# A change to a kernel

A Trainium2 kernel in raw Bass. Each change is traced through the code before it is run; then its result is given, and at the end why.

## The inputs

From the reference program:

~~~python
D_MODEL = 1024
BATCH = 1
SEQ = 512
DEPTH = 1
CHUNK = 64
N_LEFT_CHUNKS = 8
BAND = (N_LEFT_CHUNKS + 1) * CHUNK
D_MIX = D_MODEL
D_ATTN = D_MIX // 2
HEAD_DIM = 64
N_HEADS = D_ATTN // HEAD_DIM
D_POOL = D_MIX - D_ATTN
POOL_WINDOWS = (2, 4, 8, 16)
N_POOL_GROUPS = len(POOL_WINDOWS)
POOL_GROUP_DIM = D_POOL // N_POOL_GROUPS
REL_CLIP = 128
N_REL = 2 * REL_CLIP + 1
D_FF = 2816
D_IN = 3 * D_ATTN + D_POOL
EPS = 1e-6
NEG_INF = -1e30
N_DIFF_HEADS = 4
DIFF_HEAD_DIM = 64
DIFF_V_DIM = 2 * DIFF_HEAD_DIM
DIFF_WIDTH = N_DIFF_HEADS * DIFF_V_DIM
N_MLSTM_HEADS = 4
MLSTM_QK_DIM = 64
MLSTM_V_DIM = 128
MLSTM_WIDTH = N_MLSTM_HEADS * MLSTM_V_DIM
MIX_WIDTH = DIFF_WIDTH + MLSTM_WIDTH
CONV_WIDTH = 4
Q_BLOCK = 128
D_FF_2 = 4 * D_MODEL
ROPE_THETA = 10000.0
IN_WIDTH = sum(IN_SIZES)
IN_OFFSETS = tuple(int(o) for o in np.cumsum(IN_SIZES)[:-1])
CONV_CH = 2 * N_MLSTM_HEADS * MLSTM_QK_DIM
_drawn_inputs = setup_inputs
def setup_inputs(seed=0):
    out = dict(first_inputs(seed))
    for name, value in second_inputs(seed + 1).items():
        if name != "x":
            out[name + "_2"] = value
    return out
def setup_inputs(seed=0):
    import zlib
    import numpy as np
    out = dict(_drawn_inputs(seed))
    spreads = {}
    factors = {'q_norm': 4.405, 'k_norm': 4.821, 'conv_b_2': 8.0, 'b_igate_2': 8.0, 'lambda_k2_2': 6.17}
    for name, (base, spread) in spreads.items():
        noise = np.random.default_rng([zlib.crc32(name.encode()), seed]).standard_normal(out[name].shape)
        drawn = base * np.exp(spread * noise) if base else spread * noise
        out[name] = __import__('jax').numpy.asarray(drawn.astype(out[name].dtype))
    for name, factor in factors.items():
        out[name] = (out[name] * factor).astype(out[name].dtype)
    return out
~~~

## The kernel

This version passes the check below. Parts that the changes do not touch are left out, as marked.

~~~python
from contextlib import ExitStack
import numpy as np
import concourse.bass as bass
from concourse import mybir
ALU = mybir.AluOpType
ACT = mybir.ActivationFunctionType
F32 = mybir.dt.float32
F32R = mybir.dt.float32r
P = 128
S = 512
TT = S // P
D = 1024
# ... lines 13 to 15 left out
N_REL, REL_ROW = 257, 384
# ... lines 17 to 19 left out
HEADS = 8
DH = 4
MH = 4
# ... lines 23 to 27 left out
RING = 4
BANKS = 4
# ... lines 30 to 75 left out
RES, NRES = numbered([
# ... lines 77 to 94 left out
def build(nc, t):
    with ExitStack() as ctx:
        def sb(name, shape, dt=F32, stack=ctx):
            return stack.enter_context(nc.sbuf_tensor(name, shape, dt))
        def sem(name):
            return ctx.enter_context(nc.semaphore(name))
# ... lines 101 to 124 left out
        head_std = sb("head_std", [P, TT * 2 * HEADS])
        head_rstd = sb("head_rstd", [P, TT * 2 * HEADS])
# ... lines 127 to 136 left out
        far = sb("far", [HEADS, 1])
# ... lines 138 to 146 left out
        rel_rows = sb("rel_rows", [HEADS, N_REL])
        rel_back = sb("rel_back", [HEADS, REL_ROW])
# ... lines 149 to 157 left out
        with ExitStack() as s:
# ... lines 159 to 164 left out
            with ExitStack() as s2:
# ... lines 166 to 168 left out
                a_min = sb("a_min", [P, 4 * HEADS], F32, s2)
                a_sum = sb("a_sum", [P, 4 * HEADS], F32, s2)
                a_rec = sb("a_rec", [P, 4 * HEADS], F32, s2)
        with ExitStack() as s:
# ... lines 173 to 186 left out
            with ExitStack() as s2:
# ... lines 188 to 194 left out
                c_acc = sb("c_acc", [P, 4, S], F32, s2)
# ... lines 196 to 239 left out
        KEY_TILES = ((0, 64), (64, 0))
        def m_keys(h):
            return part[1][:, 8 + h, :]
        def m_queries(h):
            return part[1][:, h, :]
# ... lines 245 to 254 left out
        def d_key(h, c):
            return d_place(D_KEY, h, c)
        def d_key_low(h, c):
            return d_place(D_KEY_LOW, h, c)
# ... lines 259 to 264 stand in the diff
        def weight_of(u):
            return over[2][:, 8 + u % WSLOTS, 0:S - u % TT * P]
        def num_bank(h, j):
            return (6, 7, 1)[(2 * h + j // 2) % 3]
# ... lines 269 to 275 left out
        consts_made = sem("consts_made")
# ... lines 277 to 280 left out
        stat_ready, std_ready, rcol_ready, recip_ready = sem("stat_ready"), sem("std_ready"), sem("rcol_ready"), sem("recip_ready")
        bc_ready, rstd_ready = sem("bc_ready"), sem("rstd_ready")
# ... lines 283 to 376 left out
        rel_pad_dram = nc.dram_tensor("rel_padded_rows", [HEADS, REL_ROW], F32).ap()
        rel_rep_dram = nc.dram_tensor("rel_repeated_rows", [P, HEADS * REL_ROW], F32).ap()
# ... lines 379 to 381 left out
        y_hi, y_lo, h_rows_hi, h_rows_lo = sem("head_sq_hi"), sem("head_sq_lo"), sem("head_rows_hi"), sem("head_rows_lo")
        e_rturned, e_rows_hi, e_rows_lo = sem("d_rstd_turned"), sem("d_rows_hi"), sem("d_rows_lo")
        select_made, select4_made = sem("head_select_made"), sem("select4_made")
# ... lines 385 to 391 stand in the diff
            "gate_abs", "gate_exp", "gate_ln", "gate_rows_ready", "gate_turned", "gate_cols_ready"))
        rope_in_sem = sem("rope_tables_in")
        rows_filled = sem("rows_filled")
# ... lines 395 to 404 stand in the diff
        low_logits, f_scaled = sem("gate_low_logits_copied"), sem("gate_logits_scaled")
        e_query_hi, e_query_lo, e_key_hi, e_key_lo, e_padded = (sem("d_" + n) for n in (
            "query_hi", "query_lo", "key_hi", "key_lo", "key_pads_zero"))
        m_bc, m_score, m_diag, m_exp, m_prod, m_pv, m_floor, m_nsq, m_ncp, m_var, m_std, m_scaled, m_turned, m_norm, m_hi, m_lo = (
            sem("m_" + n) for n in ("rows_spread", "scores_ready", "diag_ready", "exp_ready", "weights_ready", "values_added", "floor_ready", "num_sq_ready",
                                    "num_copied", "variance_ready", "std_ready", "num_scaled", "num_turned",
                                    "normed", "normed_hi", "normed_lo"))
        block = ctx.enter_context(nc.Block())
        @block.sync
        def _(sp):
            sp.dma_start(const[:, 0:P], t["const"][:, 0:P]).then_inc(ident_in, 16)
            for c in range(4):
                cols = slice(2 * P * c, 2 * P * (c + 1))
# ... lines 418 to 466 left out
            sp.wait_ge(e_biased, 8 * DH)
# ... lines 468 to 483 left out
        def _(act):
# ... lines 485 to 505 left out
            def load_smalls(n):
# ... lines 507 to 511 left out
                if n == 1:
                    act.wait_ge(rel_stored, 16)
                    one = rel_pad_dram[0:1, 0:1].copy()
                    act.dma_start(rel_rep_dram, bass.AP(one.tensor, one.offset, [[0, P], [1, HEADS * REL_ROW]])).then_inc(rel_repeated, 16)
            def split_hi(b, it=None, step=0):
# ... lines 517 to 527 left out
                for piece in block_parts(b, it):
                    last = act.copy(piece(w_high[b % RING]), piece(w_raw[b % RING]))
                last.then_inc(w_hi, 1)
            def residual(sqk, n, g, dst):
                act.activation(dst[:, n, :], x[:, n, :], ACT.Identity, scale=gains[:, g, n:n + 1]).then_inc(xt_hi, 1)
                if sqk is not None:
                    square(sqk + n, x[:, n, :])
            def square(i, src, scale=1.0):
                if i >= 2:
                    act.wait_ge(sq_added, i - 1)
                act.activation(sq[:, i % 2, :], src, ACT.Square, scale=scale).then_inc(sq_ready, 1)
            def norm_std(name):
                if name == "f1":
                    act.wait_ge(token_sq, TOKEN_SQ["input"] + TT)
                    act.activation(std_col[:, 0:TT], pre_ss[:], ACT.Sqrt, bias=eps_col[:]).then_inc(std_ready, 1)
                    return
                act.wait_ge(stat_ready, NORM[name] + 1)
                act.activation(std_col[:, 0:TT], bank[4][:, 0:TT], ACT.Sqrt, scale=1.0 / D, bias=eps_col[:]).then_inc(std_ready, 1)
            def norm_copy(name, dst, extra=0):
                act.wait_ge(bc_ready, SPREAD[name] + 1 + extra)
                act.copy(dst[:], bank[5][:]).then_inc(rstd_ready, 1)
# ... lines 549 to 587 left out
            def head(name):
                def run():
                    if name != "f1":
# ... lines 591 to 597 stand in the diff
                act.wait_ge(x_turned, X_TURNED["input"] + n + 1)
                act.activation(part[0][:, n, :], x_bank(n)[:], ACT.Identity, scale=gains[:, 0, n:n + 1]).then_inc(xt_hi, 1)
                if n == 1:
                    split_hi(0)
            split_hi(1)
            for t_ in range(TT):
                act.wait_ge(token_sq, TOKEN_SQ["input"] + t_)
                act.activation(square_row, x_tok[:, t_, :], ACT.Square, scale=float(D) ** -0.5,
# ... lines 606 to 610 left out
            def ffn(f, hid):
# ... lines 612 to 614 left out
                def each(n):
# ... lines 616 to 622 left out
                    else:
                        act.activation(x[:, n, :], y_tmp[:, n % 2, :], ACT.Identity, scale=gains[:, 3, n:n + 1]).then_inc(x_new, 1)
# ... lines 625 to 630 left out
            def bias_load(h):
                if h >= 4:
                    act.wait_ge(a_biased, 2 * TT * (h // 2 - 1))
                for row0, width in ((0, 192), (64, 256)):
                    at = REL_ROW * h + P - 1 - row0
                    first = rel_rep_dram[row0:row0 + 1, at:at + 1].copy()
                    skew = bass.AP(first.tensor, first.offset, [[HEADS * REL_ROW - 1, 64], [1, width]])
# ... lines 638 to 660 left out
            act.activation(head_sq[0:2 * HEADS, 0, :], bank[4][0:2 * HEADS, :], ACT.Sqrt, scale=1.0 / 64,
                           bias=eps_col[0:2 * HEADS, :]).then_inc(h_std, 1)
# ... lines 663 to 665 left out
            act.copy(head_rows[0:2 * HEADS, :], head_sq[0:2 * HEADS, 1, :]).then_inc(h_rows_hi, 1)
            split_hi(BLK["v"] + 2 + AHEAD)
            split_hi(BLK["v"] + 3 + AHEAD)
            def a_expo(u):
# ... lines 670 to 673 left out
                act.activation(a_prob(u)[:, 0:n], a_s[:, u % 2, 0:n], ACT.Exp, scale=-1.0,
                               bias=a_min[:, u:u + 1], accum_out=a_sum[:, u:u + 1]).then_inc(a_exp, 1)
# ... lines 676 to 681 left out
            def d_keep_turned(w):
                h, q = divmod(w, TT)
                act.wait_ge(e_turned, w + 1)
                if h >= 2:
                    act.wait_ge(e_out, h - 1)
                act.copy(plain_unit(h % 2, q),
                         bank[6 + w % 2][:, 0:(q + 1) * P].rearrange("p (k n) -> p k n", n=P)).then_inc(e_kept, 1)
# ... lines 689 to 694 stand in the diff
            for w in range(2 * HEADS):
                p, q = divmod(w, TT)
                for c in range(2):
                    a_expo(2 * w + c)
                    if c == 0 and w >= 2:
                        a_turned_even(w - 2)
                if w in (5, 6, 9, 10):
                    bias_load(2 * p + q + 1)
                if w in (10, 14):
                    a_pair_hi((w - 10) // TT)
                if w in (5, 8, 12):
                    pooled_hi((5, 8, 12).index(w))
                if w in (1, 4, 8, 12):
                    split_hi(BLK["u"] + (1, 4, 8, 12).index(w) + AHEAD)
            def pool_out_hi(j):
                g = 3 - j
                act.wait_ge(acc_ready, RES["poolw"] + j + 1)
                act.activation(part[1][:, 4 + j, :], pool_bank(j)[:], ACT.Identity, scale=pool_gain[:, g:g + 1]).then_inc(ev_hi, 1)
            pooled_hi(3)
            a_turned_even(2 * HEADS - 2)
            pool_out_hi(0)
            a_turned_even(2 * HEADS - 1)
            a_pair_hi(2)
            pool_out_hi(1)
# ... lines 719 to 727 left out
            def x_copy(g):
                t_, half = divmod(g, 2)
                act.wait_ge(x_turned, X_TURNED["m2"] + g + 1)
                act.activation(x_turn[:, t_, half * S:(half + 1) * S], bank[4 + half][:], ACT.Identity,
                               scale=r_col[:, t_:t_ + 1]).then_inc(x_kept, 1)
# ... lines 733 to 740 left out
            for row, place in ((0, 64), (2, 96)):
                last = act.copy(scan[:, row, :], bank[RES["gate"] % BANKS][place:place + MH, :])
            last.then_inc(low_logits, 1)
            norm_std("m2")
            act.wait_ge(rcol_ready, 1)
            act.activation(std_col[:, TT:2 * TT], r_col[:, 3 * TT:4 * TT], ACT.Sqrt, scale=1.0 / D, bias=eps_col[:]).then_inc(std_ready, 1)
# ... lines 747 to 750 left out
            act.activation(scan[:, 2, 0:S], scan[:, 2, 0:S], ACT.Exp, scale=-1.0).then_inc(g_exp, 1)
            act.wait_ge(g_exp, 1)
            act.activation(scan[:, 2, 0:S], scan[:, 2, 0:S], ACT.Ln, bias=1.0).then_inc(g_ln, 1)
            def rope_in(i):
# ... lines 755 to 757 left out
                act.activation(rope_y[:, i % 4, :], bank[(RES["dqk"] + i) % BANKS][:], ACT.Copy,
                               scale=-0.125 if i < 4 else 1.0).then_inc(acc_free, 1)
            def d_query_hi(h):
                act.wait_ge(r_full, h + 1)
                for c in range(2):
                    last = act.copy(d_query(h, c)[HOME[c], :], over[1][HOME[c], h, :])
                last.then_inc(e_query_hi, 1)
            def d_key_hi(h):
# ... lines 766 to 768 left out
                if h == 3:
                    act.wait_ge(e_query_lo, DH)
                for c in range(2):
                    act.copy(d_key(h, c)[HOME[c], :], over[1][HOME[c], 4 + h, :])
                    last = act.copy(d_key(h, c)[OTHER[c], :], over[1][HOME[c], 4 + h, :])
                last.then_inc(e_key_hi, 1)
# ... lines 775 to 791 left out
            for i in range(TT):
                act.wait_ge(acc_ready, RES["dv"] + i + 1)
                act.activation(over[2][:, i, :], bank[(RES["dv"] + i) % BANKS][:], ACT.Identity,
                               scale=r_col[:, TT + i:TT + i + 1]).then_inc(acc_free, 1)
            def d_expo(u):
                n = (u // 2 % TT + 1) * P
                act.wait_ge(e_biased, u + 1)
                if u >= 6:
                    act.wait_ge(e_turned, u // 2 - 2)
                act.activation(d_p[:, u % 6, 0:n], d_s[:, u % 2, 0:n], ACT.Exp, scale=-1.0,
                               bias=d_min[:, u:u + 1], accum_out=d_sum[:, u:u + 1]).then_inc(e_exp, 1)
            def d_square(h):
                act.wait_ge(e_out, h + 1)
                if h >= 2:
                    act.wait_ge(e_stat, h - 1)
                act.activation(sq[:, h % 2, :], bank[h % 2][:], ACT.Square).then_inc(e_sq, 1)
                act.copy(o_diff[:, h, :], bank[h % 2][:]).then_inc(e_copied, 1)
            def value_raw(k):
                act.wait_ge(acc_ready, RES["mv"] + k + 1)
                act.activation(mv_raw[:, k, :], bank[3][:], ACT.Identity, scale=r_col[:, TT + k:TT + k + 1]).then_inc(acc_free, 1)
            def m_expo(u):
                h, k = divmod(u, TT)
                act.wait_ge(m_diag, h + 1)
                if u >= 3:
                    act.wait_ge(m_prod, u - 2)
                last = act.activation(m_e[:, u % 3, 0:P], m_dm[:, h % 2, k, :], ACT.Exp, bias=a_col[:, k, h:h + 1])
# ... lines 818 to 835 stand in the diff
                act.wait_ge(acc_free, RES["mv"] + k + 1)
                act.copy(mv_plain[:, k, :, 0:P], mv_raw[:, k, :].rearrange("p (h c) -> p h c", h=MH)).then_inc(mv_ready, 1)
            act.wait_ge(x_spilled, 16 * TT)
            for w in range(4 * DH + 8):
                if w in (0, 2, 4, 6, 8):
                    split_hi(BLK["mqk"] + w // 2 + AHEAD)
                if w in (11, 13, 15, 19):
                    value_raw((11, 13, 15, 19).index(w))
                if w < 4 * DH:
# ... lines 845 to 847 left out
                    split_hi(BLK["mv"] + 3)
                if 2 <= w < 4 * DH + 2:
                    d_keep_turned(w - 2)
# ... lines 851 to 858 stand in the diff
                    split_hi(BLK["mo"])
                if w == 21:
                    split_hi(BLK["mo"] + 1)
# ... lines 862 to 867 left out
            def m_squares(h, half):
                act.wait_ge(m_ncp, 2 * h + half + 1)
                for j in (2 * half, 2 * half + 1):
# ... lines 871 to 873 left out
                    act.activation(m_sqs[:, i % 8, :], m_num[:, h, half, j % 2 * MV:j % 2 * MV + P], ACT.Square, scale=float(P) ** -0.5,
                                   accum_out=m_ss[:, i:i + 1]).then_inc(m_nsq, 1)
            def gate_tanh(i):
                act.wait_ge(acc_free, RES["mo"] + i + 1)
                act.activation(gate_o[:, i, :], gate_o[:, i, :], ACT.Tanh, scale=0.5).then_inc(mo_tanh, 1)
            def d_normed_hi(h):
                act.wait_ge(e_full, h + 1)
                act.copy(part[1][:, 4 + h, :], d_full[:, h % 2, :]).then_inc(e_hi, 1)
            for u in range(MH * TT + 5):
                if u + 1 < MH * TT:
# ... lines 884 to 892 stand in the diff
                if u in (2, 6, 9, 12, 15):
                    split_hi(BLK["mo"] + 2 + (2, 6, 9, 12, 15).index(u))
                if u in (7, 9, 11, 13):
# ... lines 896 to 901 left out
            act.activation(m_dn[:], m_dn[:], ACT.Sqrt).then_inc(m_std, 1)
            for h in range(MH):
                act.wait_ge(m_norm, h + 1)
                act.activation(part[0][:, h, :], m_full[:, h % 2, :], ACT.Identity, scale=mlstm_gain[:, h:h + 1]).then_inc(m_hi, 1)
# ... lines 906 to 909 left out
            def mix_square(c, t_):
# ... lines 911 to 913 left out
                act.activation(sq[:, t_ % 2, :], out2_bank(c, t_)[:], ACT.Square, scale=float(D) ** -0.5,
                               accum_out=mix_ss[:, c, t_:t_ + 1]).then_inc(token_sq, 1)
            def mix_deviation(t_):
                act.wait_ge(token_sq, TOKEN_SQ["mix"] + TT + t_ + 1)
                act.wait_ge(q_ready, 1)
                act.activation(mix_std[:, t_:t_ + 1], mix_ss[:, 1, t_:t_ + 1], ACT.Sqrt, bias=mix_ss[:, 0, t_:t_ + 1]).then_inc(token_std, 1)
            def mix_hi(t_):
                for i, n in enumerate(F3_ORDER):
# ... lines 922 to 925 left out
                    act.activation(f3_in(n)[0][:, t_ * P:(t_ + 1) * P], turn_bank(t_, n),
                                   ACT.Identity, scale=gains[:, 5, n:n + 1]).then_inc(xt_hi, 1)
            def x_square(t_):
                act.wait_ge(x_new, X_NEW["post"] + t_ + 1)
                act.wait_ge(token_sq, TOKEN_SQ["x"] + t_)
                act.activation(square_row, x_rows[:, t_, :], ACT.Square, scale=float(D) ** -0.5,
# ... lines 932 to 960 left out
            def out_square(c, t_):
                act.wait_ge(o_sum, TT * c + t_ + 1)
                act.wait_ge(token_sq, TOKEN_SQ["out"] + max(TT * c + t_ - 1, 0))
                act.activation(sq[:, t_ % 2, :], f3_half(t_, c), ACT.Square, scale=float(D) ** -0.5,
# ... lines 965 to 973 left out
            for t_ in range(TT):
                out_square(1, t_)
                act.wait_ge(token_sq, TOKEN_SQ["out"] + TT + t_ + 1)
                act.activation(out_std[:, t_:t_ + 1], out_ss[:, 1, t_:t_ + 1], ACT.Sqrt, scale=pre_q[:, 1, t_:t_ + 1],
                               bias=out_ss[:, 0, t_:t_ + 1]).then_inc(token_std, 1)
        @block.vector
        def _(dve):
            chained = [0]
            def link(ins):
                chained[0] += 1
                ins.then_inc(v1, 1)
                dve.wait_ge(v1, chained[0])
            def split_lo(b, it=None, step=0):
# ... lines 987 to 993 left out
                for n, piece in enumerate(block_parts(b, it)):
                    low = gate_low(n) if beside else piece(w_low[b % RING])
                    last = dve.tensor_tensor(low, piece(w_raw[b % RING]), piece(w_high[b % RING]).bitcast(F32), ALU.subtract)
                last.then_inc(w_lo, 1)
# ... lines 998 to 1004 left out
            def norm(name):
                dve.wait_ge(std_ready, SPREAD[name] + 1)
                if SPREAD[name] > 0:
                    dve.wait_ge(bc_ready, SPREAD[name])
                dve.reciprocal(r_col[:, 0:TT], std_col[:, 0:TT]).then_inc(recip_ready, 1)
                if name == "f1":
                    split_lo(3)
                dve.wait_ge(rstd_ready, SPREAD[name] + 1)
# ... lines 1013 to 1062 left out
            def add_half(n, acc):
                dve.scalar_tensor_tensor(x[:, n, :], acc[:], 0.5, x[:, n, :], ALU.mult, ALU.add).then_inc(acc_free, 1)
            def x_keep(n):
# ... lines 1066 to 1071 stand in the diff
                                         ALU.mult, ALU.subtract).then_inc(xt_lo, 1)
                if n == 1:
                    split_lo(0)
# ... lines 1075 to 1080 left out
            def pad_rows():
# ... lines 1082 to 1086 left out
                last = rel_rows[:, N_REL - 1:N_REL].copy()
                backwards = bass.AP(last.tensor, last.offset, [list(last.ap[0]), [-1, N_REL]])
# ... lines 1089 to 1093 left out
            def small_products():
                dve.wait_ge(small_in, 16 * len(SMALL))
                for i in range(2):
                    last = dve.tensor_tensor(lam_pr[0:64, i:i + 1], lam_in[0:64, 2 * i:2 * i + 1],
                                             lam_in[0:64, 2 * i + 1:2 * i + 2], ALU.mult)
                last.then_inc(lam_made, 1)
# ... lines 1100 to 1148 left out
            dve.reciprocal(head_sq[0:2 * HEADS, 1, :], head_sq[0:2 * HEADS, 0, :]).then_inc(h_rec, 1)
            split_lo(BLK["v"] + 1 + AHEAD)
            dve.wait_ge(h_rows_hi, 1)
            dve.tensor_tensor(head_rows[32:32 + 2 * HEADS, :], head_sq[0:2 * HEADS, 1, :], head_rows[0:2 * HEADS, :].bitcast(F32),
# ... lines 1153 to 1162 left out
            def a_min_of(u):
# ... lines 1164 to 1170 left out
                dve.tensor_tensor_reduce(out=a_s[:, u % 2, 0:n], in0=bank[4 + u % 2][:, 0:n],
                                         in1=bias[:, h % 4, S - n:S], scale=1.0, scalar=3e38, op0=ALU.add,
                                         op1=ALU.min, accum_out=a_min[:, u:u + 1]).then_inc(a_biased, 1)
# ... lines 1174 to 1182 stand in the diff
                if p >= 1:
                    dve.wait_ge(a_weighed, 8 * (p - 1) + 2 * q + 2)
                dve.tensor_copy(plain_unit(1, q), bank[7][:, 0:(q + 1) * P].rearrange("p (k n) -> p k n", n=P)).then_inc(a_tlo, 1)
# ... lines 1186 to 1196 left out
            for w in range(2 * HEADS):
# ... lines 1198 to 1210 left out
                if w in (5, 8, 12):
                    pooled_lo((5, 8, 12).index(w))
                if w in (1, 4, 8, 12):
                    split_lo(BLK["u"] + (1, 4, 8, 12).index(w) + AHEAD)
# ... lines 1215 to 1220 left out
            a_norm(2 * HEADS - 1)
            pooled_lo(3)
            a_turned_odd(2 * HEADS - 2)
            a_turned_odd(2 * HEADS - 1)
# ... lines 1225 to 1248 left out
            dve.wait_ge(std_ready, SPREAD["m2"] + 1)
            link(dve.reciprocal(r_col[:, 0:TT], std_col[:, 0:TT]))
            link(dve.tensor_tensor(r_col[:, 2 * TT:3 * TT], r_col[:, 0:TT], r_col[:, 0:TT], ALU.mult))
            dve.tensor_tensor(r_col[:, 3 * TT:4 * TT], bank[4][:, TT:2 * TT], r_col[:, 2 * TT:3 * TT], ALU.mult).then_inc(rcol_ready, 1)
            dve.wait_ge(std_ready, SPREAD["m2"] + 2)
            link(dve.reciprocal(r_col[:, 2 * TT:3 * TT], std_col[:, TT:2 * TT]))
            dve.tensor_tensor(r_col[:, TT:2 * TT], r_col[:, 0:TT], r_col[:, 2 * TT:3 * TT], ALU.mult).then_inc(recip_ready, 1)
            dve.wait_ge(rstd_ready, SPREAD["m2"] + 1)
# ... lines 1257 to 1292 left out
            def d_query_lo(h):
                dve.wait_ge(e_query_hi, h + 1)
                for c in range(2):
                    last = dve.tensor_tensor(d_query(h, c)[OTHER[c], :], over[1][HOME[c], h, :],
                                             d_query(h, c)[HOME[c], :].bitcast(F32), ALU.subtract)
                last.then_inc(e_query_lo, 1)
            def d_key_lo(h):
# ... lines 1300 to 1304 left out
                for c in range(2):
                    last = dve.tensor_tensor(d_key_low(h, c)[HOME[c], :], over[1][HOME[c], 4 + h, :],
                                             d_key(h, c)[HOME[c], :].bitcast(F32), ALU.subtract)
                last.then_inc(e_key_lo, 1)
# ... lines 1309 to 1323 left out
            def d_min_of(u):
                n = (u // 2 % TT + 1) * P
                dve.wait_ge(e_score, u + 1)
                if u >= 2:
                    dve.wait_ge(e_exp, u - 1)
                dve.tensor_tensor_reduce(out=d_s[:, u % 2, 0:n], in0=bank[4 + u % 2][:, 0:n],
                                         in1=d_mask[:, S - n:S], scale=1.0, scalar=3e38, op0=ALU.add,
                                         op1=ALU.min, accum_out=d_min[:, u:u + 1]).then_inc(e_biased, 1)
            def d_combine(w):
                n = (w % TT + 1) * P
                p0, p1 = d_p[:, 2 * w % 6, 0:n], d_p[:, 2 * w % 6 + 1, 0:n]
                dve.wait_ge(e_exp, 2 * w + 2)
                link(dve.reciprocal(d_rec[:, w:w + 1], d_sum[:, 2 * w + 1:2 * w + 2]))
                link(dve.scalar_tensor_tensor(d_lam[:, w % 16:w % 16 + 1], d_sum[:, 2 * w:2 * w + 1], neg_lam[:], d_rec[:, w:w + 1],
                                              ALU.mult, ALU.mult))
                dve.scalar_tensor_tensor(p0, p1, d_lam[:, w % 16:w % 16 + 1], p0, ALU.mult, ALU.add).then_inc(e_prob, 1)
# ... lines 1340 to 1353 left out
            def m_copy(h, half):
                dve.wait_ge(m_pv, TT * h + 2 * half + 2)
                dve.tensor_copy(m_num[:, h, half, :], bank[num_bank(h, 2 * half)][:, 0:2 * MV]).then_inc(m_ncp, 1)
# ... lines 1357 to 1362 stand in the diff
                    h, home, other = 2 * (i % 2) + c, slice(64 * c, 64 * c + 64), slice(64 - 64 * c, 128 - 64 * c)
                    high = (m_queries(h) if i < 2 else m_keys(h))[home, :]
                    low = m_queries_low(h)[home, :] if i < 2 else m_keys(h)[other, :]
                    last = dve.scalar_tensor_tensor(low, c_acc[home, i, :], 0.0625 if i < 2 else 0.5, high.bitcast(F32),
                                                    ALU.mult, ALU.subtract)
                last.then_inc(c_lo, 1)
            dve.wait_ge(x_turned, X_TURNED["m2"] + 2 * TT)
            for w in range(4 * DH + 8):
                if w < 4 * DH:
# ... lines 1372 to 1375 left out
                if 1 <= w <= 4 * DH:
# ... lines 1377 to 1379 left out
                if w in (1, 3, 5, 7):
                    i = w // 2
                    dve.wait_ge(acc_ready, RES["mqk"] + i + 1)
# ... lines 1383 to 1390 stand in the diff
                if w == 22:
                    split_lo(BLK["mo"] + 1)
            dve.wait_ge(e_out, DH)
            dve.memset(mv_plain[:, :, :, P:MV], 1.0).then_inc(mv_ready, 1)
            def d_normed(h):
                dve.wait_ge(e_bc, h + 1)
                if h >= 2:
                    dve.wait_ge(e_lo, h - 1)
                dve.scalar_tensor_tensor(d_full[:, h % 2, :], o_diff[:, h, :], diff_gain[:], bank[2][:],
                                         ALU.mult, ALU.mult).then_inc(e_full, 1)
            def d_normed_lo(h):
                dve.wait_ge(e_hi, h + 1)
                dve.tensor_tensor(part[1][:, 12 + h, :], d_full[:, h % 2, :], part[1][:, 4 + h, :].bitcast(F32),
                                  ALU.subtract).then_inc(e_lo, 1)
            for u in range(MH * TT + 4):
# ... lines 1406 to 1413 left out
                if u == 1:
                    dve.wait_ge(e_stat, DH)
                    first = d_sum[:].rearrange("p (h q c) -> p q h c", h=DH, c=2)[:, :, :, 0]
                    by_token = lambda a: a[:, 0:TT * DH].rearrange("p (q h) -> p q h", h=DH)
# ... lines 1418 to 1426 stand in the diff
                if u in (3, 6, 9, 12, 15):
                    split_lo(BLK["mo"] + 2 + u // 3 - 1)
                if u in (7, 9, 11, 13):
# ... lines 1430 to 1445 left out
            link(dve.reciprocal(m_fac[:], m_dn[:]))
# ... lines 1447 to 1478 left out
            def mix_scale(t_):
                mix_gained(1, t_)
                dve.wait_ge(token_std, TOKEN_STD["mix"] + t_ + 1)
                link(dve.reciprocal(mix_r[:, t_:t_ + 1], mix_std[:, t_:t_ + 1]))
# ... lines 1483 to 1519 left out
            link(dve.reciprocal(pre_q[:, 0, :], pre_ss[:]))
# ... lines 1521 to 1543 left out
            for t_ in range(TT):
# ... lines 1545 to 1547 left out
                link(dve.reciprocal(out_r[:, t_:t_ + 1], out_std[:, t_:t_ + 1]))
# ... lines 1549 to 1552 left out
        def _(pool):
            stepped = [0]
            def link(ins):
                stepped[0] += 1
                ins.then_inc(pool_step, 1)
                pool.wait_ge(pool_step, stepped[0])
# ... lines 1559 to 1596 left out
            for h in range(DH):
# ... lines 1598 to 1605 left out
            def convolve(i):
                o, y = c_acc[:, i, :], mqk_raw[:, i, :]
# ... lines 1608 to 1613 left out
                    if back < CONV - 1:
                        link(ins)
                ins.then_inc(c_sum, 1)
# ... lines 1617 to 1622 stand in the diff
                return part[region][:, k, :], part[region][:, 8 + k, :]
            def finish(mm):
                mm.then_inc(acc_ready, 1)
# ... lines 1626 to 1632 left out
            def norm_spread(name):
# ... lines 1634 to 1636 left out
                if n > 0:
                    pe.wait_ge(rstd_ready, n)
                else:
                    pe.wait_ge(x_new, X_NEW["input"] + X_ORDER.index(3) + 1)
# ... lines 1641 to 1643 left out
                mm.then_inc(bc_ready, 1)
# ... lines 1645 to 1667 left out
            def up(name, src, gated, gen=None, after=(), done=0):
                tiles = 2 * (FT - HALF if name.endswith("1") else HALF) if gated else HALF
                def turn(it):
# ... lines 1671 to 1676 left out
                    for q in range(side, RING):
# ... lines 1678 to 1680 left out
                        if it is None and BLK[name] == 0 and q >= 2:
                            pe.wait_ge(x_new, X_NEW["input"] + (X_ORDER.index(6) + 1 if q == 2 else DT))
# ... lines 1683 to 1765 left out
            def turn_rstd(dst, n, ready, done):
                pe.wait_ge(ready, 1)
                for t_ in range(TT):
                    mm = pe.transpose(dst[0:n, t_ * P:(t_ + 1) * P], head_rstd[:, n * t_:n * (t_ + 1)], CI(C_IDENT))
# ... lines 1770 to 1791 left out
            def side_steps(name, first, last, src, out=3):
                for step in range(first, last):
# ... lines 1794 to 1804 left out
            def a_scores(w):
                p, q = divmod(w, TT)
                n = (q + 1) * P
                for c in range(2):
# ... lines 1809 to 1812 left out
                    rows_ = slice(64 * c, 64 * c + 64)
# ... lines 1814 to 1836 left out
            def pool_product(j):
# ... lines 1838 to 1841 left out
                elif j < 3:
                    pe.wait_ge(a_biased, 4 * HEADS - 2 + j)
                else:
                    pe.wait_ge(a_thi, 2 * HEADS)
                pe.wait_ge(pd_lo, j + 1)
                hi, lo = w_tiles(BLK["poolw"])
                finish(split3(pe, pool_bank(j)[:], hi[:, g, :], lo[:, g, :], part[1][:, 4 + j, :], part[1][:, 12 + j, :], True, True, j == 0))
            def a_turn(w):
# ... lines 1850 to 1856 stand in the diff
                        place = k if c == 0 else q - k
                        mm = pe.transpose(bank[6 + c][:, place * P:(place + 1) * P], a_prob(u)[:, k * P:(k + 1) * P], CI(C_IDENT))
                    mm.then_inc(a_turned, 1)
            def d_turn(w):
                h, q = divmod(w, TT)
                pe.wait_ge(e_prob, w + 1)
                if w >= 2:
                    pe.wait_ge(e_kept, w - 1)
# ... lines 1865 to 1867 left out
                mm.then_inc(e_turned, 1)
            def d_weigh(h, k):
                if k == 0:
                    pe.wait_ge(e_kept, TT * (h + 1))
                    if h >= 2:
                        pe.wait_ge(e_copied, h - 1)
                mm = pe.matmul(bank[h % 2][:, k * P:], over[2][:, k, P * h:P * (h + 1)], plain_keys(h % 2, k), start=k == 0, stop=k == TT - 1)
                if k == TT - 1:
                    mm.then_inc(e_out, 1)
# ... lines 1877 to 1881 left out
            for w in range(2 * HEADS):
# ... lines 1883 to 1889 left out
            a_turn(2 * HEADS - 2)
# ... lines 1891 to 1893 left out
            a_turn(2 * HEADS - 1)
# ... lines 1895 to 1920 left out
            def turn_x(g):
                t_, half = divmod(g, 2)
                if g == 0:
                    pe.wait_ge(x_new, X_NEW["f2"] + DT)
                    pe.wait_ge(rstd_ready, SPREAD["m2"] + 1)
# ... lines 1926 to 1947 left out
            def d_scores(u):
# ... lines 1949 to 1955 left out
                if u >= 2:
                    pe.wait_ge(e_biased, u - 1)
                out, queries = bank[4 + u % 2][:, 0:n], d_query(h, c)[:, q * P:(q + 1) * P]
                pe.matmul(out, queries, d_key(h, c)[:, 0:n], start=True, stop=False)
                pe.matmul(out, queries, d_key_low(h, c)[:, 0:n], start=False, stop=True).then_inc(e_score, 1)
# ... lines 1961 to 1967 left out
            def d_stat(h):
                pe.wait_ge(e_sq, h + 1)
                head_sums(bank[2], h, sq[:, h % 2, :]).then_inc(e_stat, 1)
            def m_spread_max(h):
                if h == 0:
                    pe.wait_ge(e_copied, 3)
# ... lines 1974 to 1976 left out
            def m_scores(u):
                h, k = divmod(u, TT)
                if u == 0:
                    pe.wait_ge(e_biased, 8 * DH)
# ... lines 1981 to 1985 left out
                out, keys = bank[4 + u % 2][:, 0:S - k * P], m_keys(h)[:, k * P:(k + 1) * P]
                pe.matmul(out, keys, m_queries(h)[:, k * P:], start=True, stop=False)
                pe.matmul(out, keys, m_queries_low(h)[:, k * P:], start=False, stop=True).then_inc(m_score, 1)
            def m_values(u):
# ... lines 1990 to 1993 left out
                if j % 2 == 0:
                    half = 2 * h + j // 2
                    if half == 2:
                        pe.wait_ge(e_copied, DH)
# ... lines 1998 to 2000 left out
                for k in range(j + 1):
                    cols = slice((j - k) * P, (j - k + 1) * P)
                    mm = pe.matmul(out, weight_of(TT * h + k)[:, cols], mv_plain[:, k, h, :], start=(k == 0), stop=(k == j))
                mm.then_inc(m_pv, 1)
            def side_values(name, first, last, region):
                for step in range(first, last):
# ... lines 2007 to 2024 left out
            for w in range(4 * DH + 8):
                if w < 4 * DH:
# ... lines 2027 to 2032 left out
                if 7 <= w < 4 * DH + 7:
                    d_weigh(*divmod(w - 7, TT))
                if 2 <= w < 4 * DH + 2:
                    d_turn(w - 2)
                if w % 2 == 0 or w >= 4 * DH:
# ... lines 2038 to 2042 left out
            for u in range(MH * TT + 2):
                if u < MH * TT:
# ... lines 2045 to 2047 left out
                    if u == 1:
                        d_stat(DH - 1)
                    if u == 4:
                        turn_rstd(bank[2], DH, e_rec, e_rturned)
                    if u in (6, 8, 10, 12):
                        h = u // 2 - 3
                        pe.wait_ge(e_rows_lo, 1)
                        if h >= 1:
                            pe.wait_ge(e_full, h)
                        spread4(bank[2], h, rstd_rows).then_inc(e_bc, 1)
# ... lines 2058 to 2063 left out
            def mix2_in(k):
                if k < 4:
                    pe.wait_ge(e_lo, k + 1)
# ... lines 2067 to 2077 left out
            def out2_step(c, t_, k, new):
                hi, lo = w_tiles(BLK["out2"] + 4 * c + k // 2, S)
                m_hi, m_lo_ = mix2(k)
                cols = slice(t_ * P, (t_ + 1) * P)
# ... lines 2082 to 2104 left out
            pe.wait_ge(e_full, DH)
# ... lines 2106 to 2136 left out
            def up_half(q, half, x_ready):
                hi, lo = w_tiles(BLK["f3_up0"] + q)
                out = bank[(RES["f3_up0"] + q) % BANKS]
                cols = slice(2 * P * half, 2 * P * (half + 1))
# ... lines 2141 to 2156 left out
            def token_step(name, c, t_, k, new):
                hi, lo = w_tiles(BLK[name] + 8 * c + k // 2, S)
                cols = slice(t_ * P, (t_ + 1) * P)
# ... lines 2160 to 2163 left out
            def token_down(name, c, hid, last):
                for k in range(last):
# ... lines 2166 to 2208 left out
~~~

## The check

Each version is built for the chip and then run in the instruction-level simulator with its race detector on. The run must end, and the outputs must be finite and agree with the reference within bounds. A version can fail by a data race, a semaphore race, a deadlock, NaN or inf, wrong values, a read of memory that it has not written, or a refusal by the build. The simulator fills memory that was never written with NaN and refuses most reads of bytes that still belong to an earlier tile.

## Change 1, to the kernel above

~~~diff
--- before.py
+++ after.py
@@ -259,6 +259,7 @@
         HOME, OTHER = (slice(0, 64), slice(64, 128)), (slice(64, 128), slice(0, 64))
         CONV_ORDER = (0, 2, 1, 3)
         head_sums_at = part[2][:, 16, :]
+        exponents = head_std[:, 2 * TT * DH:3 * TT * DH]
         def a_prob(u):
             return a_p[:, u % 6, :] if u % 6 < 3 else (sq[:, 0, :], sq[:, 1, :], sq_sum[:, 0, :])[u % 6 - 3]
         mv_plain = over[2][:].rearrange("p a b -> p (a b)")[:, 0:TT * MH * MV].rearrange("p (k h c) -> p k h c", k=TT, h=MH)
@@ -385,7 +386,7 @@
         a_score, a_biased, a_exp, a_turned, a_thi, a_tlo, a_weighed, a_ohi, a_olo = (sem(n) for n in (
             "scores_ready", "scores_biased", "exp_ready", "probs_turned", "turned_hi",
             "turned_lo", "values_weighed", "head_out_hi", "head_out_lo"))
-        a_normed = sem("probs_normed")
+        a_recip, a_normed, a_scaled = sem("sums_inverted"), sem("odd_probs_normed"), sem("even_probs_normed")
         far_copied = sem("far_copied")
         pool_done, pd_hi, pd_lo = sem("pooled"), sem("pooled_hi"), sem("pooled_lo")
         g_abs, g_exp, g_ln, g_rows, g_turn, g_cols = (sem(n) for n in (
@@ -395,10 +396,10 @@
         tables_scaled = sem("rope_tables_scaled")
         r_perm, r_cos = [sem("rope_swapped0"), sem("rope_swapped1")], sem("rope_cos_ready")
         r_full = sem("rope_ready")
-        e_score, e_biased, e_exp, e_prob, e_turned, e_kept, e_out, e_sq, e_copied, e_stat, e_var, e_std, e_rec, e_bc, e_full, e_hi, e_lo = (
+        e_score, e_biased, e_exp, e_prob, e_turned, e_kept, e_out, e_sq, e_copied, e_stat, e_var, e_rec, e_bc, e_full, e_hi, e_lo = (
             sem("d_" + n) for n in ("scores_ready", "scores_masked", "exp_ready", "probs_ready", "probs_turned",
                                     "turned_kept", "out_ready", "sq_ready", "out_copied", "stat_added",
-                                    "variance_ready", "std_ready", "rstd_ready", "bc_ready", "normed", "normed_hi", "normed_lo"))
+                                    "variance_ready", "rstd_ready", "bc_ready", "normed", "normed_hi", "normed_lo"))
         c_sum, c_tanh, c_act, c_hi, c_lo, mo_tanh = (sem(n) for n in (
             "conv_ready", "conv_tanh", "conv_silu", "conv_hi", "conv_lo", "gate_o_tanh"))
         mv_ready = sem("mv_ready")
@@ -591,7 +592,7 @@
                         norm_std(name)
                     norm_copy(name, rstd)
                 return run
-            act.wait_ge(consts_made, 2)
+            act.wait_ge(consts_made, 3)
             act.activation(mix_std[:, 0:1], eps_col[:], ACT.Identity, scale=1.0).then_inc(ev_hi, 1)
             act.wait_ge(gain_in, 16)
             for n in range(DT):
@@ -689,6 +690,10 @@
             def pooled_hi(j):
                 act.wait_ge(pool_done, j + 1)
                 act.copy(part[1][:, 4 + j, :], u_pad[:, 3 - j, PAD:]).then_inc(pd_hi, 1)
+            def a_scale(w):
+                n = (w % TT + 1) * P
+                act.wait_ge(a_recip, w + 1)
+                act.activation(a_prob(2 * w)[:, 0:n], a_prob(2 * w)[:, 0:n], ACT.Identity, scale=a_rec[:, 2 * w:2 * w + 1]).then_inc(a_scaled, 1)
             def a_pair_hi(p):
                 act.wait_ge(a_weighed, 8 * p + 8)
                 act.copy(part[1][:, p, :], bank[p % 2][:]).then_inc(a_ohi, 1)
@@ -818,18 +823,6 @@
                 if k < TT - 1:
                     last = act.activation(m_e[:, u % 3, P:S - k * P], bank[0][:, (k + 1) * P:], ACT.Exp, bias=a_col[:, k, h:h + 1])
                 last.then_inc(m_exp, 1)
-            def conv_hi(i):
-                act.wait_ge(c_act, i + 1)
-                if i < 2:
-                    act.wait_ge(e_score, 8 * (2 * i + 2))
-                for c in range(2):
-                    h, home = 2 * (i % 2) + c, slice(64 * c, 64 * c + 64)
-                    if i < 2:
-                        for r0 in KEY_TILES[c]:
-                            last = act.activation(m_queries(h)[r0:r0 + 64, :], c_acc[home, i, :], ACT.Copy, scale=0.0625)
-                    else:
-                        last = act.activation(m_keys(h)[home, :], c_acc[home, i, :], ACT.Copy, scale=0.5)
-                last.then_inc(c_hi, 1)
             def value_copy(k):
                 if k == 0:
                     act.wait_ge(e_out, DH)
@@ -851,8 +844,6 @@
                 if 10 <= w < 14:
                     act.wait_ge(c_sum, w - 9)
                     act.activation(mqk_raw[:, w - 10, :], c_acc[:, w - 10, :], ACT.Tanh, scale=0.5).then_inc(c_tanh, 1)
-                if w in (13, 15, 17, 18):
-                    conv_hi(CONV_ORDER[(13, 15, 17, 18).index(w)])
                 if w == 20:
                     act.wait_ge(g_cols, 1)
                     act.activation(floor_col[:], comb_col, ACT.Exp, scale=-1.0).then_inc(m_floor, 1)
@@ -884,9 +875,6 @@
                     m_expo(u + 1)
                 if u < 2:
                     value_copy(u + 2)
-                if u == 1:
-                    act.wait_ge(e_var, 1)
-                    act.activation(head_std[:, 0:TT * DH], head_std[:, 0:TT * DH], ACT.Sqrt).then_inc(e_std, 1)
                 if u == 4:
                     act.wait_ge(e_rturned, 1)
                     act.copy(rstd_rows[0:DH, :], bank[2][0:DH, :]).then_inc(e_rows_hi, 1)
@@ -1066,6 +1054,7 @@
                 dve.tensor_copy(x[:, n, :], x_bank(n)[:]).then_inc(x_new, 1)
             dve.memset(eps_col[:], EPS).then_inc(consts_made, 1)
             dve.memset(r_col[:], 0.0).then_inc(consts_made, 1)
+            dve.memset(exponents, -0.5).then_inc(consts_made, 1)
             for n in range(DT):
                 dve.wait_ge(xt_hi, GEN["f1"] + n + 1)
                 dve.scalar_tensor_tensor(part[0][:, 8 + n, :], x_bank(n)[:], gains[:, 0, n:n + 1], part[0][:, n, :].bitcast(F32),
@@ -1174,9 +1163,10 @@
             def a_norm(w):
                 n = (w % TT + 1) * P
                 dve.wait_ge(a_exp, 2 * w + 2)
-                link(dve.reciprocal(a_rec[:, 2 * w:2 * w + 2], a_sum[:, 2 * w:2 * w + 2]))
-                for u in (2 * w, 2 * w + 1):
-                    dve.tensor_scalar(a_prob(u)[:, 0:n], a_prob(u)[:, 0:n], a_rec[:, u:u + 1], None, ALU.mult).then_inc(a_normed, 1)
+                dve.reciprocal(a_rec[:, 2 * w:2 * w + 2], a_sum[:, 2 * w:2 * w + 2]).then_inc(a_recip, 1)
+                dve.wait_ge(a_recip, w + 1)
+                u = 2 * w + 1
+                dve.tensor_scalar(a_prob(u)[:, 0:n], a_prob(u)[:, 0:n], a_rec[:, u:u + 1], None, ALU.mult).then_inc(a_normed, 1)
             def a_turned_odd(w):
                 p, q = divmod(w, TT)
                 dve.wait_ge(a_turned, 2 * w + 2)
@@ -1357,6 +1347,18 @@
             def conv_silu(i):
                 dve.wait_ge(c_tanh, i + 1)
                 dve.scalar_tensor_tensor(c_acc[:, i, :], mqk_raw[:, i, :], 1.0, c_acc[:, i, :], ALU.add, ALU.mult).then_inc(c_act, 1)
+            def conv_hi(i):
+                dve.wait_ge(c_act, 4)
+                if i == 1:
+                    dve.wait_ge(e_score, 8 * DH)
+                for c in range(2):
+                    h, home = 2 * (i % 2) + c, slice(64 * c, 64 * c + 64)
+                    if i < 2:
+                        for r0 in KEY_TILES[c]:
+                            last = dve.tensor_scalar(m_queries(h)[r0:r0 + 64, :], c_acc[home, i, :], 0.0625, None, ALU.mult)
+                    else:
+                        last = dve.tensor_scalar(m_keys(h)[home, :], c_acc[home, i, :], 0.5, None, ALU.mult)
+                last.then_inc(c_hi, 1)
             def conv_lo(i):
                 dve.wait_ge(c_hi, CONV_ORDER.index(i) + 1)
                 for c in range(2):
@@ -1383,8 +1385,10 @@
                     dve.tensor_tensor(mqk_raw[:, i, :], bank[3][:], rstd[:], ALU.mult).then_inc(acc_free, 1)
                 if 11 <= w < 15:
                     conv_silu(w - 11)
-                if w in (15, 16, 18, 19):
-                    conv_lo(CONV_ORDER[(15, 16, 18, 19).index(w)])
+                if w >= 14 and w < 18:
+                    conv_hi(CONV_ORDER[w - 14])
+                if 15 <= w < 19:
+                    conv_lo(CONV_ORDER[w - 15])
                 if w == 21:
                     m_diag_of(0)
                     split_lo(BLK["mo"])
@@ -1418,9 +1422,6 @@
                     link(dve.scalar_tensor_tensor(by_token(head_rstd), first, EPS, first, ALU.mult, ALU.mult))
                     dve.scalar_tensor_tensor(head_std[:, 0:TT * DH], bank[2][:, 0:TT * DH], 1.0 / P, head_rstd[:, 0:TT * DH],
                                              ALU.mult, ALU.add).then_inc(e_var, 1)
-                if u == 2:
-                    dve.wait_ge(e_std, 1)
-                    dve.reciprocal(head_rstd[:, 0:TT * DH], head_std[:, 0:TT * DH]).then_inc(e_rec, 1)
                 if u == 5:
                     dve.wait_ge(e_rows_hi, 1)
                     dve.tensor_tensor(rstd_rows[32:32 + MH, :], bank[2][0:MH, :], rstd_rows[0:MH, :].bitcast(F32), ALU.subtract).then_inc(e_rows_lo, 1)
@@ -1617,6 +1618,9 @@
                 pool.wait_ge(c_sum, i + 1)
             for i in range(4):
                 convolve(i)
+            pool.wait_ge(consts_made, 3)
+            pool.wait_ge(e_var, 1)
+            pool.tensor_tensor(head_rstd[:, 0:TT * DH], head_std[:, 0:TT * DH], exponents, ALU.pow).then_inc(e_rec, 1)
         @block.tensor
         def _(pe):
             def parts(region, k):
@@ -1850,7 +1854,7 @@
                 q = w % TT
                 for c in range(2):
                     u = 2 * w + c
-                    pe.wait_ge(a_normed, u + 1)
+                    pe.wait_ge(a_normed if c else a_scaled, w + 1)
                     if w >= 1:
                         pe.wait_ge(a_tlo if c else a_thi, w)
                     for k in range(q + 1):
~~~

### Trace

1. The hunks in order.
- Constants: `exponents` names `head_std[:, 32:48]` (2·TT·DH = 32, 3·TT·DH = 48, `head_std` is 64 wide).
- Semaphores: `a_normed` is now the odd-unit count, and `a_recip` and `a_scaled` are new.
- Semaphores: `e_std` and its name string are removed.
- ACT start: the wait on `consts_made` goes from 2 to 3.
- ACT: `def a_scale(w)` is added. It reads `a_rec`, rewrites `a_prob(2 * w)` and increments `a_scaled`.
- ACT: `conv_hi` is removed, along with its calls at w = 13, 15, 17, 18.
- ACT: the Sqrt over `head_std` at u == 1 is removed.
- DVE start: a third memset writes -0.5 to `exponents`.
- DVE `a_norm`: the reciprocal now increments `a_recip`, and only unit 2w+1 is multiplied.
- DVE: `conv_hi` is added and called at w = 14..17. `conv_lo` is called at 15..18.
- DVE: the `head_rstd` reciprocal at u == 2 is removed.
- Pool: a `pow` writes `head_rstd[:, 0:16]` and increments `e_rec`.
- PE `a_turn`: waits on `a_normed if c else a_scaled` at w + 1.

2. `e_std`: is any user left? The printed wait (DVE, u == 2) and the printed increment (ACT, u == 1) both go. The semaphore tuple drops one name and one string together: 17 names remain on the left, and the strings drop to 17 likewise. No printed line still names it.

3. `consts_made`: three DVE memsets stand one after another, each incrementing by 1, so a value of 3 means all are complete. DVE issues them without waiting for the ACT activation behind the wait. ACT's start is therefore not held for ever by this count. Any further wait on it in left-out lines is not visible.

4. `exponents`: are columns 32:48 overwritten before Pool reads them? The printed writer of `head_std` in the second half is `head_std[:, 0:TT * DH]`, columns 0:16. Those are disjoint. Uses of the full 64 columns in the first attention's statistics could lie in lines 1100 to 1148, which are left out. No finding rests on them.

5. Pool `pow`: operands are `head_std[:, 0:16]`, `exponents` and `head_rstd[:, 0:16]`, all SBUF and [128, 16], so the rule that GpSimd cannot touch PSUM (the Trainium skill's PSUM page) is kept. It waits for `e_var` >= 1, which DVE raises at u == 1 after its last write of `head_std`; DVE's read of `head_rstd` as a summand is in that same instruction. PE's `turn_rstd(bank[2], DH, e_rec, e_rturned)` waits on `e_rec` 1. Value: var^-0.5, the same as reciprocal of Sqrt. The order is closed by `pool.wait_ge(e_var, 1)`.

6. DVE `conv_hi`, first trip: at w = 14, `conv_silu(3)` is issued just before, so `c_act` reaches 4 and `dve.wait_ge(c_act, 4)` can be met. That also fences the same-engine read of `c_acc`. `CONV_ORDER[0]` = 0 writes `m_queries(0)` and `m_queries(1)`, with no `e_score` wait. The old wait was 8·2 = 16. DVE itself waits in `d_min_of(u)` for `e_score` >= u + 1, and by w = 14 units near 28 have passed, so 16 is covered by DVE program order, provided the left-out lines 1372 to 1375 call `d_min_of(2w)` and onward.
Middle trip, w = 16: i = 1 waits for `e_score` 32. PE's last `d_scores(31)` needs `e_biased` >= 30, which `d_min_of(29)` gives at w = 14. No cycle.
Last trip, w = 17: i = 3.

7. `conv_lo` follows: w = 15 takes `CONV_ORDER[0]` and waits for `c_hi` 1. At w = 15, `conv_hi(2)` is issued first, then `conv_lo(0)`. At w = 18 it waits for `c_hi` 4, raised by w = 17. The `c_hi` increments are all from DVE, and each wait has its increment earlier on the same queue. The writes of `conv_hi`, new on DVE, each have a single SBUF input, so no two-input quadrant mismatch is added.

8. DVE `a_norm(w)`: `a_sum` is read after `a_exp` >= 2w + 2, the reciprocal increments `a_recip` once per w, and `dve.wait_ge(a_recip, w + 1)` orders the scalar read that follows. For w = 0, `a_recip` = 1 and unit 1 is scaled; `a_normed` = 1. For w = 15, `a_normed` = 16. PE's odd wait `a_normed >= w + 1` then matches.

9. PE `a_turn(w)`, c = 0: for w = 0 it waits for `a_scaled` >= 1. Who raises it? The only line naming that increment is the last of `a_scale`: `.then_inc(a_scaled, 1)`. So the question is whether `a_scale` is ever called.
The ACT first-attention loop is printed whole: `for w in range(2 * HEADS):` runs `a_expo(2 * w + c)`, `a_turned_even(w - 2)` for c == 0 and w >= 2, `bias_load`, `a_pair_hi`, `pooled_hi` and `split_hi`. None of these lines is `a_scale(w)`, and the diff adds none there. After the loop come `pooled_hi(3)`, `a_turned_even(14)`, `pool_out_hi(0)`, `a_turned_even(15)`, `a_pair_hi(2)`, `pool_out_hi(1)`.

10. Could a left-out line call it? Those lines are unchanged from the passing version, in which neither `a_scaled` nor this `a_scale` existed. The hunk offsets also agree: +1 entering the `a_scale` hunk, +4 from it, and the next hunk goes from 818 to 823, so no insertion hides between. A call in an unchanged line would have had no such function to call before. Hence `a_scaled` stays 0.

11. Following the stall. PE, in `a_turn(0)`, stands at `pe.wait_ge(a_scaled, 1)`. `a_turned` never reaches 1. On ACT, the expos of w = 0, 1 and 2's first run as far as slots allow, then `a_turned_even(0)` after `a_expo(4)` needs a turn of unit 0 that PE has not made. ACT stops there. DVE runs `a_norm` for the first units, then stops at `dve.wait_ge(a_turned, 2 * w + 2)` or at `e`-independent scores PE will not issue. Nothing on any queue can raise `a_scaled`, so this holds on every schedule.

12. Is anything met before the stall? Up to that point the changed work is the third memset, the `consts_made` wait and `a_norm`. The ACT and DVE accesses to `a_rec`, `a_sum` and unit 2w+1 are ordered as in step 8. Unit 2w is untouched after `a_exp`, so no new pair of accesses races. The removed Sqrt, the new `conv_hi` and the Pool `pow` all lie beyond the stall.

13. Weighing: one fault is certain and comes first, the semaphore `a_scaled` that PE waits on and no executed instruction increments. The rest of the change looks sound in its printed part. The forecast is a deadlock in the first attention's transposes.

Verdict before the run: it deadlocks (chance of passing: 2 in 100).

### Result

The version deadlocked.

~~~text
DeadlockException: Deadlock detected!
simulate(): machine quiescent with 33 timeline(s) still parked — deadlock:
  core 0 I-1125: parked on SemWait { wait: SyncWait { sync_type: semaphore, id: 183, ant_name: Some("probs_turned"), wait_mode: sem_ge_imm, wait_value: Some(1), wait_reg: None }, receive_overhead_ns: 8 }
  core 0 I-247: parked on SemWait { wait: SyncWait { sync_type: semaphore, id: 123, ant_name: Some("w_used"), wait_mode: sem_ge_imm, wait_value: Some(82), wait_reg: None }, receive_overhead_ns: 0 }
  core 0 I-3071: parked on SemWait { wait: SyncWait { sync_type: semaphore, id: 183, ant_name: Some("probs_turned"), wait_mode: sem_ge_imm, wait_value: Some(2), wait_reg: None }, receive_overhead_ns: 7 }
  core 0 I-4695: parked on SemWait { wait: SyncWait { sync_type: semaphore, id: 125, ant_name: Some("acc_free"), wait_mode: sem_ge_imm, wait_value: Some(74), wait_reg: None }, receive_overhead_ns: 8 }
  core 0 I-6136: parked on SemWait { wait: SyncWait { sync_type: semaphore, id: 191, ant_name: Some("even_probs_normed"), wait_mode: sem_ge_imm, wait_value: Some(1), wait_reg: None }, receive_overhead_ns: 29 }
[cut]
~~~

## Trying a fix

Steps 9 to 11 found this fault. I-6136 is parked on `even_probs_normed` >= 1, which is `a_scaled` in `a_turn(0)`; the two `probs_turned` waits for 1 and 2 follow from it. The message is cut. A repair has to call `a_scale` once per w, after `a_expo(2 * w + 1)` and before `a_turned_even(w)`.

~~~diff
--- before.py
+++ after.py
@@ -704,4 +704,6 @@
                     if c == 0 and w >= 2:
                         a_turned_even(w - 2)
+                if w >= 1:
+                    a_scale(w - 1)
                 if w in (5, 6, 9, 10):
                     bias_load(2 * p + q + 1)
@@ -717,4 +719,5 @@
                 act.activation(part[1][:, 4 + j, :], pool_bank(j)[:], ACT.Identity, scale=pool_gain[:, g:g + 1]).then_inc(ev_hi, 1)
             pooled_hi(3)
+            a_scale(2 * HEADS - 1)
             a_turned_even(2 * HEADS - 2)
             pool_out_hi(0)
~~~

ACT now raises `a_scaled` sixteen times, each before the turned copy that needs it, and each wait on `a_recip` orders the scaling behind both exponentials. The placement one trip late assumes that DVE likely calls `a_norm(w - 1)` early in trip w, as its lone call after the loop suggests. The hidden risks are the columns of `exponents` and the moved `conv_hi`, neither of which the failed run reached. Passing is likelier than not. Chance of passing: 68 in 100.

The patched version passed the check.

The run confirms the cause: the patched version passed in the simulator, though it was not run on a chip. The patch cures the fault, since the even units are scaled before PE turns them, and gives up no part of the change. "neither of which the failed run reached" is false for the columns of `exponents`: DVE's memset of them runs at the start, and only Pool's read of them lies beyond the stall. The place one trip late rested on a guess at left-out lines.

## Why change 1 failed

A wait needs an increment that some queue executes; a `then_inc` inside a function that is never called gives none. The rule comes from the code and the run. Before the change, DVE's `a_norm` scaled both units itself and raised `a_normed` for each, so its existing calls covered PE's waits. A chip would hang too (not run); the Trainium skill's page "Debugging Trainium Hangs" names unsatisfiable semaphore waits as a cause.

The trace in hindsight. The forecast was right, by the true cause. Step 9 decided it, and step 10 excluded the left-out lines; its offsets recount correctly (1 + 4 = 5, 818 to 823).

Step 2 is false: "17 names remain on the left, and the strings drop to 17 likewise". Both lists go from 17 to 16, so the conclusion that they stay paired holds.

Step 4 left open whether lines not printed overwrite `exponents`, and step 6 leaned on left-out `d_min_of` calls. The patched version keeps these parts and passed in the simulator, which settles those doubts there only.

To carry over. When a change moves part of a step to another engine behind a new semaphore, find the executed call that raises it, not only the function that contains the `then_inc`, and check that it is called for every count waited for, each call standing before any wait of that engine on a result that depends on it.
